# A change to a kernel

A Trainium2 kernel in Tile. Each change is traced through the code before it is run; then its result is given, and at the end why.

## The inputs

From the reference program:

~~~python
D_MODEL = 2048
BATCH = 1
SEQ = 256
DEPTH = 1
HEAD_DIM = 128
GRID_W = 64
Q_BLOCK = 128
A_Q_HEADS = 8
A_KV_HEADS = 2
A_GROUP = A_Q_HEADS // A_KV_HEADS
B_HEADS = 8
WIN_ROWS_MAX = 8
WIN_COLS = 16
A_WIDTH = A_Q_HEADS * HEAD_DIM
B_WIDTH = B_HEADS * HEAD_DIM
MIX_WIDTH = A_WIDTH + B_WIDTH
A_KV_WIDTH = A_KV_HEADS * HEAD_DIM
IN_WIDTH = A_WIDTH + 2 * A_KV_WIDTH + 3 * B_WIDTH
D_FF = 4 * D_MODEL
PLE_DIM = 256
ROPE_THETA = 10000.0
ROPE_AXIS_DIM = HEAD_DIM // 2
NORM_EPS = 1e-6
CTX_LEN = 256
D_CONV = D_MODEL // 2
CONV_WIDTH = 31
CONV_PAD = (CONV_WIDTH - 1) // 2
D_HGRN = D_MODEL // 2
HGRN_HEAD_DIM = 128
HGRN_HEADS = D_HGRN // HGRN_HEAD_DIM
HGRN_CHUNK = 64
D_FF_2 = 4 * D_MODEL
N_MOD = 6
EPS = 1e-6
D_IN = 5 * D_HGRN + 2 * D_CONV + 2 * D_MODEL
_drawn_inputs = setup_inputs
def setup_inputs(seed=0):
    out = dict(first_inputs(seed))
    for name, value in second_inputs(seed + 1).items():
        if name != "x":
            out[name + "_2"] = value
    return out
def setup_inputs(seed=0):
    import zlib
    import numpy as np
    out = dict(_drawn_inputs(seed))
    spreads = {}
    factors = {'q_norm': 3.73,
     'k_norm': 3.203,
     'pre_ple_norm': 5.635,
     'ctx_2': 8.0,
     'c_ctx_2': 8.0,
     'b_mod_2': 3.637,
     'norm_pre_mix_2': 5.952,
     'norm_post_mix_2': 7.9,
     'norm_pre_mlp_2': 6.643,
     'norm_post_mlp_2': 7.849,
     'conv_dw_b_2': 64.0,
     'conv_ln_g_2': 64.0,
     'conv_ln_b_2': 200.0,
     'hgrn_lb_logits_2': 8.0,
     'hgrn_norm_g_2': 8.0}
    for name, (base, spread) in spreads.items():
        noise = np.random.default_rng([zlib.crc32(name.encode()), seed]).standard_normal(out[name].shape)
        drawn = base * np.exp(spread * noise) if base else spread * noise
        out[name] = __import__('jax').numpy.asarray(drawn.astype(out[name].dtype))
    for name, factor in factors.items():
        out[name] = (out[name] * factor).astype(out[name].dtype)
    return out
~~~

## The kernel

This version passes the check below. Parts that the changes do not touch are left out, as marked.

~~~python
import math
from collections import deque
from contextlib import ExitStack
import numpy as np
import concourse.bacc as bacc
import concourse.bass as bass
import concourse.tile as tile
from concourse import bass_utils, mybir
from concourse._compat import with_exitstack
F32 = mybir.dt.float32
F32R = mybir.dt.float32r
U8 = mybir.dt.uint8
AF = mybir.ActivationFunctionType
ALU = mybir.AluOpType
AX = mybir.AxisListType
P = 128
T = 256
D = 2048
KT = D // P
FF = 8192
NB = 512
HD = 128
EPS = 1e-6
SCALE = 1.0 / math.sqrt(HD)
NEG = -1.0e30
GRID_W = 64
CONV_W = 31
NRAW = 6
NSPLIT = 4
CREDIT = 1.8
TAILS = (3, 3, 4, 4)
SPLITS = {2: 2, 3: 2, 4: 1}
WARM = 6
AHEAD = 2
CREDIT_A = 1.7
CREDIT_M = 2.2
COST_C = 2.6
VEC_A = (6, 0)
VEC_M = 98
VEC_G = 14
VEC_B = 0
VEC_ORDER = (0, 1, 2, 12, 3, 4, 13, 5, 6, 14, 7, 15, 16, 17, 18, 19, 8, 9, 10, 11, 20, 21, 22, 23)
VEC_C = 0
COLS = {}
def _col_layout():
    off = 0
    for name, n in (
        ("pre_mix_norm", 16), ("pre_mlp_norm", 16), ("pre_ple_norm", 16),
        ("norm_pre_mix_2", 16), ("norm_pre_mlp_2", 16), ("norm_post_mix_2", 16), ("norm_post_mlp_2", 16), ("c_2", 16), ("c_ctx_2", 16),
        ("b_mod_2", 96), ("conv_dw_b_2", 8), ("conv_ln_g_2", 8), ("conv_ln_b_2", 8),
        ("hgrn_norm_g_2", 8), ("hgrn_lb_logits_2", 32), ("conv_dw_w_2", 8 * CONV_W),
    ):
        COLS[name] = (off, n)
        off += n
    return off
NCOLS = _col_layout()
class Lhs:
    def __init__(self):
        self.parts, self.ready = {}, set()
    def put(self, k0, hi, lo):
        for i in range(hi.shape[1]):
            self.parts[k0 + i] = (hi[:, i], lo[:, i])
    def __getitem__(self, kt):
        return self.parts[kt]
class Unit:
    def __init__(self, mode, w, lhs, evac=None, kts=None, first=True, last=True, ps=None, pre=None,
                 half=None, tail=0):
        self.mode, self.w, self.lhs, self.evac = mode, w, lhs, evac
        self.kts = list(kts) if kts is not None else list(range(w.shape[0] // P))
        self.first, self.last, self.pre, self.half, self.tail = first, last, pre, half, tail
        self.ps = ps if ps is not None else {}
@with_exitstack
def tile_two_blocks(ctx: ExitStack, tc: tile.TileContext, a: dict):
    nc = tc.nc
    PS = bass.MemoryType.PSUM
    pool = lambda n, b, **kw: ctx.enter_context(tc.tile_pool(name=n, bufs=b, **kw))
    cp = pool("cp", 1)
    big = pool("big", 6)
    mid = pool("mid", 2)
    tmp = pool("tmp", 4)
    t2p = pool("t2p", 4)
    stp = pool("stp", 16)
    stp2 = pool("stp2", 3)
    drp = pool("drp", 1, space=bass.MemoryType.DRAM)
    vap = pool("vap", 2)
    wp = pool("wp", 1)
    accp = pool("accp", 2, space=PS)
    msp = pool("msp", 4, space=PS)
    ctx.enter_context(tc.manual_schedule())
    act, dve, pool_e, pe = nc.scalar, nc.vector, nc.gpsimd, nc.tensor
    cnt = [0]
    def nm(s):
        cnt[0] += 1
        return f"{s}_{cnt[0]}"
    def slot(dt=F32):
        return big.tile([P, 4096], dt, tag="big", name=nm("big"))
    def slot8(dt=F32):
        return mid.tile([P, 2048], dt, tag="mid", name=nm("mid"))
    def t4(dt=F32):
        return tmp.tile([P, 1024], dt, tag="tmp", name=nm("tmp"))
    def t2():
        return t2p.tile([P, 512], F32, tag="t2", name=nm("t2"))
    def st(n):
        return stp.tile([P, 16], F32, tag="st", name=nm("st"))[:, 0:n]
    def bank():
        return msp.tile([P, 512], F32, tag="ms", name=nm("ms"))
    def lhs16(lhs):
        h, l = slot(F32R), slot(F32R)
        lhs.put(0, h.rearrange("p (k t) -> p k t", t=T), l.rearrange("p (k t) -> p k t", t=T))
        return lhs
    def lhs_pair(lhs, k0, t):
        s = t.rearrange("p (a k t) -> p a k t", a=2, t=T)
        lhs.put(k0, s[:, 0], s[:, 1])
        return s[:, 0], s[:, 1]
    def stt(out, in0, scalar, in1, op0=ALU.mult, op1=ALU.add):
        dve.scalar_tensor_tensor(out, in0, scalar, in1, op0=op0, op1=op1)
    def tt(out, in0, in1, op):
        dve.tensor_tensor(out=out, in0=in0, in1=in1, op=op)
    def ts(out, in0, s1, s2=None, op0=ALU.mult, op1=None):
        if op1 is None:
            dve.tensor_scalar(out, in0, s1, None, op0=op0)
        else:
            dve.tensor_scalar(out, in0, s1, s2, op0=op0, op1=op1)
    def actf(out, in_, func, **kw):
        act.activation(out=out, in_=in_, func=func, **kw)
    def f32(ap):
        return ap.bitcast(F32)
    cols = cp.tile([P, NCOLS], F32, name="cols")
    ident = cp.tile([P, P], F32, name="ident")
    ones = cp.tile([P, P], F32, name="ones")
    hmask = cp.tile([P, 14, 64], U8, name="hmask")
    gain0 = cp.tile([P, 16], F32, name="gain0")
    nhalf = cp.tile([P, 1], F32, name="nhalf")
    modc = cp.tile([P, 128], F32, name="modc")
    silc = cp.tile([P, 32], F32, name="silc")
    lbt = cp.tile([P, 32], F32, name="lbt")
    sblk = cp.tile([P, 64], F32, name="sblk")
    def col(name, i=None):
        o, n = COLS[name]
        return cols[:, o:o + n] if i is None else cols[:, o + i:o + i + 1]
    lanes = {"a": deque(), "b": deque(), "c": deque()}
    credit, rate = [0.0], [CREDIT]
    def run_lane(k):
        q = lanes[k]
        if not q:
            return False
        try:
            credit[0] -= next(q[0]) or 0.0
        except StopIteration:
            q.popleft()
            return run_lane(k)
        return True
    vops = deque()
    def tick():
        credit[0] = max(min(credit[0] + rate[0], rate[0]), -1.5)
        run_lane("a")
        for k in ("c", "b"):
            if credit[0] > 0:
                run_lane(k)
        for _ in range(min(len(vops), 2 + len(vops) // 6)):
            vops.popleft()()
    def flush(ks="acb"):
        while any(run_lane(k) for k in ks):
            pass
    def need(lhs, kt):
        while kt not in lhs.ready:
            assert any(run_lane(k) for k in "acb"), "operand never made"
    def rms_pow(out, ss, n):
        tmpv = st(out.shape[1])
        ts(tmpv, ss, 1.0 / n, EPS, ALU.mult, ALU.add)
        rsqrt(out, tmpv)
    def rsqrt(out, x):
        pool_e.tensor_tensor(out=out, in0=x, in1=nhalf.to_broadcast([P, out.shape[1]]), op=ALU.pow)
    def split_into(lhs, kt, src):
        hi, lo = lhs[kt]
        actf(hi, src, AF.Copy)
        tt(lo, src, f32(hi), ALU.subtract)
    def diag(rs):
        d = stp2.tile([P, P], F32, tag="diag", name=nm("diag"))
        ts(d, ident, rs)
        return d
    def tr_pair(src, pr, lhs, s1, b1=None, rs=None):
        pb = bank().rearrange("p (j t) -> p j t", j=2)
        for h in range(2):
            for j in range(2):
                kt = 2 * pr + j
                o, x = pb[:, j, h * P:(h + 1) * P], src[:, h, kt * P:(kt + 1) * P]
                if rs is None:
                    pe.transpose(o, x, ident)
                else:
                    pe.matmul(o, lhsT=x, rhs=rs[h], start=True, stop=True)
        def evac():
            for j in range(2):
                kt = 2 * pr + j
                hi, lo = lhs[kt]
                if b1 is None:
                    actf(hi, pb[:, j], AF.Copy, scale=s1[:, kt:kt + 1])
                    stt(lo, pb[:, j], s1[:, kt:kt + 1], f32(hi), ALU.mult, ALU.subtract)
                else:
                    actf(hi, pb[:, j], AF.Identity, scale=s1[:, kt:kt + 1], bias=b1[:, kt:kt + 1])
                    y = t2()[:, 0:T]
                    if j == 0:
                        ts(y, pb[:, j], s1[:, kt:kt + 1], b1[:, kt:kt + 1], ALU.mult, ALU.add)
                    else:
                        actf(y, pb[:, j], AF.Identity, scale=s1[:, kt:kt + 1], bias=b1[:, kt:kt + 1])
                    tt(lo, y, f32(hi), ALU.subtract)
                lhs.ready.add(kt)
        return evac
    def tr_pairs(src, lhs, s1, b1=None, rs=None, cost=1.3):
        ev = None
        for pr in range(9):
            if ev is not None:
                ev()
            if pr < 8:
                ev = tr_pair(src, pr, lhs, s1, b1, rs)
            yield cost
    nsl = lambda w, c0: w[:, c0:c0 + NB]
    subs = []
    def add(u):
        for i in range(0, len(u.kts), 2):
            subs.append((u, i, min(2, len(u.kts) - i)))
    raws, his, los, nsplit = {}, {}, {}, [0]
    ring = {n: [wp.tile([P, 2, NB], dt, name=f"w{n}_{i}") for i in range(k)]
            for n, k, dt in (("raw", NRAW, F32), ("hi", NSPLIT, F32R), ("lo", NSPLIT, F32R))}
    def emit_dma(i):
        u, k0, n = subs[i]
        raw = ring["raw"][i % NRAW]
        r0 = u.kts[k0] * P
        nc.sync.dma_start(out=raw[:, 0:n], in_=u.w[r0:r0 + n * P, :].rearrange("(k p) n -> p k n", p=P))
        raws[i] = raw
    def emit_split(i):
        u, k0, n = subs[i]
        raw = raws.pop(i)
        m = nsplit[0] % NSPLIT
        nsplit[0] += 1
        hi, lo = ring["hi"][m], ring["lo"][m]
        actf(hi[:, 0:n], raw[:, 0:n], AF.Copy)
        tt(lo[:, 0:n], raw[:, 0:n], f32(hi[:, 0:n]), ALU.subtract)
        his[i], los[i] = hi, lo
    def emit_vec(i):
        u, k0, n = subs[i]
        u.evac(u, raws.pop(i), k0, n, i % NRAW)
    def emit_mm(i):
        u, k0, n = subs[i]
        if k0 == 0:
            if u.pre is not None:
                u.pre()
            if u.first:
                ps = accp.tile([P, 1024], F32, tag="acc", name=nm("acc"))
                u.ps["t"], u.ps["h"] = ps, [bank() if u.tail else ps[:, 0:NB], ps[:, NB:2 * NB]]
        ps, halves = u.ps["t"], u.ps["h"]
        held.append((his.pop(i), los.pop(i), [u.kts[k0 + j] for j in range(n)]))
        done = k0 + n == len(u.kts)
        tail = u.tail and k0 + 2 * u.tail >= len(u.kts)
        if u.mode == "nat":
            for s in range(2):
                if s == 0:
                    nat_mm(u, halves[s], held[-1:], s)
                elif not tail:
                    nat_mm(u, halves[s], held, s)
                elif done:
                    u.half(halves[0], 0)
                    nat_mm(u, halves[s], held, s)
                    take_more(i, SPLITS[u.tail])
        else:
            hi, lo, kts = held[0]
            for kt in kts:
                need(u.lhs, kt)
            for part, (w, xi) in enumerate(((hi, 0), (lo, 0), (hi, 1))):
                for j, kt in enumerate(kts):
                    x = u.lhs[kt][xi]
                    first = u.first and kt == u.kts[0] and part == 0
                    last = u.last and kt == u.kts[-1] and part == 2
                    for b in range(4):
                        pe.matmul(ps[:, b * T:(b + 1) * T], lhsT=w[:, j, b * P:(b + 1) * P], rhs=x,
                                  start=first and b % 2 == 0, stop=last and b % 2 == 1)
        if not tail or done:
            held.clear()
        if done:
            credit[0] -= 1.2
            if u.half is not None:
                if not tail:
                    u.half(halves[0], 0)
                u.half(halves[1], 1)
            elif u.evac is not None:
                u.evac(ps)
    held = []
    def nat_mm(u, o, parts, s):
        sl = slice(s * P, (s + 1) * P)
        for hi, lo, kts in parts:
            for j, kt in enumerate(kts):
                need(u.lhs, kt)
                xh, xl = u.lhs[kt]
                first, last = u.first and kt == u.kts[0], u.last and kt == u.kts[-1]
                pe.matmul(o, lhsT=xh[:, sl], rhs=hi[:, j], start=first, stop=False)
                pe.matmul(o, lhsT=xh[:, sl], rhs=lo[:, j], start=False, stop=False)
                pe.matmul(o, lhsT=xl[:, sl], rhs=hi[:, j], start=False, stop=last)
    rows = lambda ap: ap.rearrange("(s p) d -> p s d", p=P)
    H = {"x": slot().rearrange("p (s d) -> p s d", s=2), "dram": a["x"][0]}
    h, xin = H["x"], rows(a["x"][0])
    def spill():
        H["dram"] = drp.tile([T, D], F32, name=nm("xs"))
        pool_e.dma_start(out=rows(H["dram"]), in_=H["x"])
    def reload():
        H["x"] = slot().rearrange("p (s d) -> p s d", s=2)
        pool_e.dma_start(out=H["x"], in_=rows(H["dram"]))
    def load_x(b):
        sl = slice(b * T, (b + 1) * T)
        nc.sync.dma_start(out=h[:, :, sl], in_=xin[:, :, sl])
    nc.scalar.dma_start(out=ident, in_=a["ident"])
    dve.memset(ones, 1.0)
    warm = bank()
    nc.scalar.dma_start(out=gain0, in_=a["cols"][:, 0:16])
    actf(silc, ones[:, 0:32], AF.Copy)
    for i in range(WARM):
        pe.matmul(warm[:, 0:P], lhsT=ones, rhs=ones, start=True, stop=True)
    dve.memset(nhalf, -0.5)
    lhs_in = lhs16(Lhs())
    def rowtile(dst, src, n):
        pool_e.dma_start(out=dst, in_=src.rearrange("(o n) -> o n", o=1).to_broadcast([P, n]))
    rstd0 = cp.tile([P, 2], F32, name="rstd0")
    rstd1 = cp.tile([P, 2], F32, name="rstd1")
    att = slot()
    qaT = att[:, 0:2048].rearrange("p (h t) -> p h t", h=8)
    kaT = att[:, 2048:2560].rearrange("p (h t) -> p h t", h=2)
    va = att[:, 2560:3072].rearrange("p (s c) -> p s c", s=2)
    tabs = att[:, 3072:4096].rearrange("p (k s d) -> p k s d", k=4, s=2)
    def start_task():
        ss = st(8)
        def squares(b):
            for s in range(2):
                actf(t2(), h[:, s, b * NB:(b + 1) * NB], AF.Square, accum_out=ss[:, s * 4 + b:s * 4 + b + 1])
# ... lines 333 to 345 left out
    def prep_task():
# ... lines 347 to 379 left out
        yield 1.0
    lanes["a"].append(start_task())
    lanes["b"].append(prep_task())
    mixT = lhs16(Lhs())
    def ev_scaled(dst, ps, rstd):
        while "rstd0" not in S:
            assert run_lane("a")
        for s in range(2):
            actf(dst[:, s], ps[:, s * NB:(s + 1) * NB], AF.Copy, scale=rstd[:, s:s + 1])
# ... lines 389 to 415 left out
    def tr_heads(nat, c0, nh, dstT, key):
        yield 0.0
        for p0 in range(0, nh, 2):
            pb = bank().rearrange("p (j t) -> p j t", j=2)
            for j in range(2):
                for s in range(2):
                    c = c0 + (p0 + j) * HD
                    pe.transpose(pb[:, j, s * P:(s + 1) * P], nat[:, s, c:c + HD], ident)
            actf(dstT[:, p0:p0 + 2], pb, AF.Copy)
            if p0 + 2 >= nh:
                S[key] = True
            yield 0.0
    def heads_task(hs, keys):
        n = len(hs)
        pt, ptT = {}, {}
        while any(k not in S for k in keys):
            yield 0.0
        for i in range(n + 2):
            if i >= 2:
                kt, _, _, v, _ = hs[i - 2]
                po = bank()[:, 0:T]
                w = ptT.pop(i - 2)
                for ks in range(2):
                    pe.matmul(po, lhsT=v[:, ks], rhs=w[:, ks], start=ks == 0, stop=ks == 1)
                split_into(mixT, kt, po)
                mixT.ready.add(kt)
            if 1 <= i <= n:
                w = pt.pop(i - 1)
                pb = bank().rearrange("p (k t) -> p k t", k=2)
                for ks in range(2):
                    for s in range(2):
                        pe.transpose(pb[:, ks, s * P:(s + 1) * P], w[:, s, ks * P:(ks + 1) * P], ident)
                wT = t2().rearrange("p (k t) -> p k t", k=2)
                actf(wT, pb, AF.Copy)
# ... lines 450 to 473 left out
    def ev_qa(u):
        def f(ps):
            nat = t4().rearrange("p (s c) -> p s c", s=2)
            ev_scaled(nat, ps, rstd0)
            lanes["c"].append(norm_rope_task(nat, 0, 4, 0, qaT[:, 4 * u:4 * u + 4], ("q", u)))
        return f
    def ev_kva(ps):
        nat = t4().rearrange("p (s c) -> p s c", s=2)
        ev_scaled(nat, ps, rstd0)
        dve.tensor_copy(va, nat[:, :, 256:512])
        lanes["c"].append(norm_rope_task(nat, 0, 2, 2, kaT, "ka"))
        lanes["b"].append(heads_task([(i, qaT[:, i], kaT[:, i // 4], va[:, :, (i // 4) * HD:(i // 4 + 1) * HD], None)
                                      for i in range(8)], [("q", 0), ("q", 1), "ka"]))
    grp = {}
    def ev_b(g, which):
        def f(ps):
            if which == 0:
                while g == 1 and ("heads", 0) not in S:
                    assert run_lane("c") or run_lane("b")
                s = slot()
                grp[g] = dict(q=s[:, 0:1024].rearrange("p (h t) -> p h t", h=4),
# ... lines 495 to 509 left out
            if which == 2:
                ev_scaled(gd["v"], ps, rstd0)
                for hh in range(4):
                    tt(gd["b"][:, hh], gd["b"][:, hh], gd["m"], ALU.add)
                lanes["b"].append(heads_task([(8 + 4 * g + i, gd["q"][:, i], gd["k"][:, i],
                                               gd["v"][:, :, i * HD:(i + 1) * HD], gd["b"][:, i]) for i in range(4)],
                                             [(g, 0), (g, 1)]))
                return
            nat = t4().rearrange("p (s c) -> p s c", s=2)
            ev_scaled(nat, ps, rstd0)
            lanes["c"].append(tr_heads(nat, 0, 4, gd["q" if which == 0 else "k"], (g, which)))
        return f
    w_o = a["w_o"][0]
    S = {}
    def new_mix():
        S["mix"] = slot().rearrange("p (s d) -> p s d", s=2)
        S["ss"] = st(8)
    def sq_gain(nb, s, src, after, scale=None):
# ... lines 528 to 541 left out
    def sq_gain_later(nb, s, src, scale=None):
        def task():
            yield 0.0
            sq_gain(nb, s, src, None, scale)
            yield 0.6
        lanes["a"].append(task())
    def set_blocks(mix, last=None):
        S["blk"] = [mix[:, :, nb * NB:(nb + 1) * NB] for nb in range(4)]
        if last is not None:
            S["blk"][3] = last
    def ev_mix(nb, after=None):
        def f(ps, s):
            if nb == 0 and s == 0:
                new_mix()
                set_blocks(S["mix"])
            sq_gain(nb, s, ps, after)
        return f
    def resid_rs(s):
        while ("part", s) not in S:
            assert run_lane("a")
        part, q, q2 = S.pop(("part", s))
        s1, rs = st(1), st(1)
        ts(s1, S["ss"][:, s * 4 + 3:s * 4 + 4], q2, part, ALU.mult, ALU.add)
        rsqrt(rs, s1)
        if q is not None:
            tt(rs, rs, q, ALU.mult)
        return rs
    def upd(rs, b, s, dst=None):
        x = H["x"][:, s, b * NB:(b + 1) * NB]
        stt(x if dst is None else dst, S["blk"][b][:, s], rs, x, ALU.mult, ALU.add)
    def reload_proj():
        E["e"] = slot().rearrange("p (s d) -> p s d", s=2)
        pool_e.dma_start(out=E["e"], in_=rows(E["dram"]))
    def after_resid(lhs, gcol, rstd_out, then, wait):
        def f(s):
            rs = resid_rs(s)
            if s == 0:
                for b in range(4):
                    upd(rs, b, s)
            else:
                lhs16(lhs)
                upd(rs, 0, s)
                upd(rs, 1, s)
                lanes["a"].append(task(rs))
        def task(rs):
            x = H["x"]
# ... lines 588 to 613 left out
    def after_mod(lhs, sc0, sh0, dst, gname, tail=True):
        ss, dg = st(8), []
        def sums(s, b):
            sl = slice(b * NB, (b + 1) * NB)
            actf(t2(), H["x"][:, s, sl], AF.Square, scale=D ** -0.5, accum_out=ss[:, s * 4 + b:s * 4 + b + 1])
        def rstd(s):
            part, s1, rs = st(1), st(1), st(1)
            dve.tensor_reduce(out=part, in_=ss[:, s * 4:s * 4 + 3], axis=AX.X, op=ALU.add)
            ts(s1, ss[:, s * 4 + 3:s * 4 + 4], part, EPS, ALU.add, ALU.add)
            rsqrt(rs, s1)
            dg.append(diag(rs))
        def update(s, rs):
            for b in range(4):
                upd(rs, b, s)
                if tail:
                    sums(s, b)
            if not tail:
                yield 2.6
                for b in range(4):
                    sums(s, b)
                    if b % 2 == 1:
                        yield 0.3
            rstd(s)
        def first():
            yield from update(0, resid_rs(0))
            mk_scale(dst, sc0, gname)
        def f(s):
            if s == 0:
                if tail:
                    deque(first(), 0)
            else:
                lhs16(lhs)
                lanes["a" if tail else "b"].append(task(resid_rs(1)))
        def task(rs):
            if not tail:
# ... lines 649 to 664 left out
    def load_row(src, nb):
        t = t2()
        rowtile(t, src[nb * NB:(nb + 1) * NB], NB)
        S["gain", nb] = t
    u_lhs = Lhs()
    psA, psB = {}, {}
    def mlp(w_up, w_dn, lhs, pre_last, after, tail, scale=None):
# ... lines 672 to 674 left out
            def f(ps):
                if u == 0:
                    chunks[c] = lhs_pair(dl[c // 2], 8 * (c % 2), slot(F32R))
                hi, lo = (z[:, 4 * u:4 * u + 4] for z in chunks[c])
                r = t4()
                actf(r, ps, AF.Relu)
                actf(r, r, AF.Square)
                rv = r.rearrange("p (k t) -> p k t", t=T)
                actf(hi, rv, AF.Copy)
                tt(lo, rv, f32(hi), ALU.subtract)
                k0 = 8 * (c % 2) + 4 * u
                dl[c // 2].ready.update(range(k0, k0 + 4))
            return f
        def ev_dn(d, nb):
            def f(ps):
                if d == 0 and nb == 0:
                    new_mix()
                pv = ps.rearrange("p (s c) -> p s c", s=2)
                dst = S["mix"][:, :, nb * NB:(nb + 1) * NB]
                if d == 0:
                    actf(dst, pv, AF.Copy)
                else:
                    tt(dst, dst, pv, ALU.add)
            return f
        def ev_last(nb):
            def f(ps, s):
                if nb == 3 and s == 0:
                    set_blocks(S["mix"], t4().rearrange("p (s c) -> p s c", s=2))
                elif nb == 0 and s == 0:
                    set_blocks(S["mix"])
                dst = S["mix"][:, s, nb * NB:(nb + 1) * NB]
                tt(dst, dst, ps, ALU.add)
                if nb < 3:
                    sq_gain_later(nb, s, dst, scale)
                else:
                    sq_gain(nb, s, dst, after, scale)
            return f
        def up(c):
            return [Unit("T", nsl(w_up, c * 1024 + u * NB), lhs, ev_up(c, u))
                    for u in range(2)]
        def down(d):
            wd = w_dn[d * 2048:(d + 1) * 2048, :]
            if d < 3:
                return [Unit("nat", nsl(wd, nb * NB), dl[d], ev_dn(d, nb)) for nb in range(4)]
            return [Unit("nat", nsl(wd, nb * NB), dl[d], pre=pre_last(nb), half=ev_last(nb), tail=tail if nb == 3 else 0)
                    for nb in range(4)]
# ... lines 721 to 723 left out
    def ev_vec(blk, with_ctx, st_):
        def f(u, raw, k0, n, slot_):
            def op(j, kt, c):
                def g():
                    if kt == 0 and c == 0:
                        st_["acc"] = vap.tile([P, 1024], F32, tag="vacc", name=nm("vacc")).rearrange(
                            "p (c n) -> p c n", c=2)
                    acc = st_["acc"][:, c]
                    sc = silc[:, c * 16 + kt:c * 16 + kt + 1]
                    if kt == 0:
                        ts(acc, raw[:, j], sc)
                    else:
                        stt(acc, raw[:, j], sc, acc)
                    if kt == 15 and c == int(with_ctx):
                        lanes["a"].append(finish_vec(blk, with_ctx, st_["acc"]))
                g.slot = slot_
                return g
# ... lines 741 to 762 left out
    def gate_row_task(c0, nb):
        dg = t2()
        for j in range(4):
            ts(dg[:, j * P:(j + 1) * P], ident, modc[:, c0 + nb * 4 + j:c0 + nb * 4 + j + 1])
        S["gain", nb] = t2()
        yield 0.5
        yield 0.0
        pb = bank()
        for j in range(4):
            pe.matmul(pb[:, j * P:(j + 1) * P], lhsT=ones, rhs=dg[:, j * P:(j + 1) * P], start=True, stop=True)
        actf(S["gain", nb], pb, AF.Copy)
        yield 0.0
# ... lines 775 to 781 left out
    def add_mixed(units, n):
        steps = [(u, i, min(2, len(u.kts) - i)) for u in units for i in range(0, len(u.kts), 2)]
        done = 0
        for k, step in enumerate(steps):
            subs.append(step)
            while done < n * (k + 1) // len(steps):
                subs.append(vec_all.pop(0))
                done += 1
    def silu_c():
        cc = cols[:, COLS["c_2"][0]:COLS["c_2"][0] + 32]
        actf(silc, cc, AF.Sigmoid)
        tt(silc, silc, cc, ALU.mult)
# ... lines 794 to 805 left out
    pre_units.append(Unit("nat", nsl(w_o, 512), mixT, half=ev_mix(1), kts=range(12, 16), first=False, ps=psB))
    pre_units.append(Unit("nat", nsl(w_o, 1024), mixT, half=ev_mix(2), pre=lambda: (reload(), row_o(2)(), lanes["b"].append(p_task()))))
    pre_units.append(Unit("nat", nsl(w_o, 1536), mixT, pre=row_o(3), tail=TAILS[0],
                          half=ev_mix(3, after_resid(u_lhs, col("pre_mlp_norm"), rstd1, spill, 2))))
    p_lhs = Lhs()
    E = {}
# ... lines 812 to 825 left out
    def ev_proj(nb):
        def f(ps):
            if nb == 0:
                E["e"] = slot().rearrange("p (s d) -> p s d", s=2)
            actf(E["e"][:, :, nb * NB:(nb + 1) * NB], ps.rearrange("p (s c) -> p s c", s=2), AF.Copy)
            if nb == 3:
                E["dram"] = drp.tile([T, D], F32, name=nm("ps"))
                pool_e.dma_start(out=rows(E["dram"]), in_=E["e"])
                del E["e"]
        return f
# ... lines 836 to 840 left out
    def mk_scale(dst, sc0, gname):
        stt(dst, modc[:, sc0:sc0 + 16], 1.0, col(gname), ALU.add, ALU.mult)
# ... lines 843 to 856 left out
    def ctx_task():
        cn = slot().rearrange("p (s d) -> p s d", s=2)
        pool_e.dma_start(out=cn, in_=a["ctx_2"][0].rearrange("(s p) d -> p s d", p=P))
        while any(("vec", b) not in S for b in range(8)):
            yield 0.0
        mk_scale(s_m, 16, "norm_pre_mix_2")
# ... lines 863 to 871 left out
    C = {}
    def lb_col(d, hd):
        return lbt[:, d * 8 + hd:d * 8 + hd + 1], lbt[:, 16 + d * 8 + hd:16 + d * 8 + hd + 1]
    def forget(f, ps, d, g):
        actf(f, ps, AF.Sigmoid)
        for i in range(4):
            lb, omlb = lb_col(d, 4 * g + i)
            fi = f[:, i * T:(i + 1) * T]
            ts(fi, fi, omlb, lb, ALU.mult, ALU.add)
# ... lines 881 to 913 left out
    def ev_ctx(g, which):
        def f(ps):
            if which == 0:
                C[g] = t4().rearrange("p (s c) -> p s c", s=2)
                actf(C[g], ps.rearrange("p (s c) -> p s c", s=2), AF.Copy)
                return
            ft = t4()
            forget(ft, ps, which - 1, g)
            lanes["b"].append(ctx_state_task(g, which - 1, ft))
        return f
    ctx_units = [Unit("nat" if k == 0 else "T", nsl(w2, 1024 * k + NB * g), c_lhs, ev_ctx(g, k))
                 for g in range(2) for k in range(3)]
    rate_at = {}
    def set_rate(r):
        rate_at[len(subs)] = r
# ... lines 929 to 932 left out
    for u in pre_units[9:13]:
        add(u)
    set_rate(CREDIT)
    add_mixed(pre_units[13:-1], VEC_A[1])
    add(pre_units[-1])
    for u in proj_units:
        add(u)
    rstd2 = cp.tile([P, 2], F32, name="rstd2")
    def before_ple(nb):
        def f():
            load_row(a["post_mlp_norm"][0], nb)
            if nb == 0:
                lanes["b"].append(ctx_task())
        return f
    def before_gate(nb):
        def f():
            load_row(a["post_ple_norm"][0], nb)
        return f
    g_lhs = Lhs()
    mlp1 = mlp(a["w_up"][0], a["w_down"][0], u_lhs, before_ple,
               after_resid(g_lhs, col("pre_ple_norm"), rstd2, reload_proj, 3), TAILS[1], rstd1)
    for u in mlp1[:2]:
        add(u)
    add_mixed(mlp1[2:-1], VEC_M)
    for u in [mlp1[-1], *ctx_units[:3]]:
        add(u)
    def ev_gate(nb):
        def f(ps, s):
            if s == 0:
                E["s"] = t4().rearrange("p (s c) -> p s c", s=2)
                if nb == 0:
                    while "e" not in E:
                        assert run_lane("a")
                    S["mix"] = E.pop("e")
                    S["ss"] = st(8)
                    set_blocks(S["mix"])
                elif nb == 3:
                    set_blocks(S["mix"], E["s"])
            sg = E["s"][:, s]
            actf(sg, ps, AF.Sigmoid, scale=rstd2[:, s:s + 1])
            dst = S["mix"][:, s, nb * NB:(nb + 1) * NB]
            tt(dst, dst, sg, ALU.mult)
            if nb < 3:
                sq_gain_later(nb, s, dst)
            else:
                sq_gain(nb, s, dst, after_gate)
        return f
    w_gate = a["w_ple_gate"][0]
    add_mixed([Unit("nat", nsl(w_gate, nb * NB), g_lhs, half=ev_gate(nb), pre=before_gate(nb)) for nb in range(4)], VEC_G)
    after_gate = after_mod(x_lhs, 16, 0, s_m, "norm_pre_mix_2", tail=False)
    add_mixed(ctx_units[3:], VEC_C)
    u_T = Lhs()
    V = {}
    def cwt(b, j):
        o = COLS["conv_dw_w_2"][0] + b * CONV_W + j
        return cols[:, o:o + 1]
    def ev_cg(g):
        def f(ps):
            V["sig"] = t4()
            actf(V["sig"], ps, AF.Sigmoid)
        return f
    def ev_cv(g):
        def f(ps):
            if g == 0:
                s = slot()
                V["pad"] = s[:, 0:1504].rearrange("p (b r c) -> p b r c", b=4, r=4)
                V["co"] = s[:, 2048:4096].rearrange("p (b t) -> p b t", b=8)
                pool_e.memset(s[:, 0:1504], 0.0)
                tt(s[:, 0:1504].rearrange("p (r c) -> p r c", c=94)[:, :, 15:79],
                   ps.rearrange("p (r c) -> p r c", c=64), V["sig"].rearrange("p (r c) -> p r c", c=64), ALU.mult)
                lanes["c"].append(conv_h_task())
            else:
                V["uv"] = t4().rearrange("p (b t) -> p b t", b=4)
                tt(V["uv"], ps.rearrange("p (b t) -> p b t", b=4), V["sig"].rearrange("p (b t) -> p b t", b=4), ALU.mult)
                lanes["c"].append(conv_v_task())
        return f
    def conv_h_task():
        co, pad = V["co"], V["pad"]
        for j in range(CONV_W):
            for b in range(4):
                o = co[:, b].rearrange("p (r c) -> p r c", c=64)
                src = pad[:, b, :, j:j + 64]
                if j == 0:
                    ts(o, src, cwt(b, j), col("conv_dw_b_2", b), ALU.mult, ALU.add)
                else:
                    stt(o, src, cwt(b, j), o, ALU.mult, ALU.add)
            yield 1.6
    def conv_v_task():
        co, uv = V["co"], V["uv"]
        for dr in (0, 1, -1, 2, -2, 3, -3):
            n = (4 - abs(dr)) * 64
            o0, i0 = (0, dr * 64) if dr > 0 else (-dr * 64, 0)
            for b in range(4):
                o, u = co[:, 4 + b, o0:o0 + n], uv[:, b, i0:i0 + n]
                if dr == 0:
                    ts(o, u, cwt(4 + b, 15), col("conv_dw_b_2", 4 + b), ALU.mult, ALU.add)
                else:
                    stt(o, u, cwt(4 + b, 15 + dr), o, ALU.mult, ALU.add)
            yield 1.2
        yield from conv_ln_task()
    def conv_ln_task():
        co = V["co"]
        pm = bank()[:, 0:T]
        for b in range(8):
            pe.matmul(pm, lhsT=ones, rhs=co[:, b], start=b == 0, stop=b == 7)
        yield 0.0
        pmb = pm.rearrange("p (o t) -> p o t", o=1).to_broadcast([P, 4, T])
        for q in range(2):
            stt(co[:, 4 * q:4 * q + 4], pmb, -1.0 / 1024, co[:, 4 * q:4 * q + 4], ALU.mult, ALU.add)
        sq = [t4().rearrange("p (b t) -> p b t", b=4) for _ in range(2)]
        for q in range(2):
            actf(sq[q], co[:, 4 * q:4 * q + 4], AF.Square)
        yield 2.4
        pv = bank()[:, 0:2]
        for s in range(2):
            for b in range(8):
                pe.matmul(pv[:, s:s + 1], lhsT=sq[b // 4][:, b % 4, s * P:(s + 1) * P], rhs=ones[:, 0:1],
                          start=b == 0, stop=b == 7)
        rs = st(2)
        rms_pow(rs, pv, 1024)
        rt = t2()[:, 0:T]
        for s in range(2):
            ts(rt[:, s * P:(s + 1) * P], ones, rs[:, s:s + 1])
        yield 0.4
        pr = bank()[:, 0:T]
        for s in range(2):
            pe.matmul(pr[:, s * P:(s + 1) * P], lhsT=rt[:, s * P:(s + 1) * P], rhs=ident, start=True, stop=True)
        yield 0.0
        prb = pr.rearrange("p (o t) -> p o t", o=1).to_broadcast([P, 4, T])
        uh, ul = lhs_pair(u_T, 0, slot(F32R))
        for q in range(2):
            z = co[:, 4 * q:4 * q + 4]
            tt(z, z, prb, ALU.mult)
            for b in range(4 * q, 4 * q + 4):
                ts(co[:, b], co[:, b], col("conv_ln_g_2", b), col("conv_ln_b_2", b), ALU.mult, ALU.add)
            yield 1.9
            sg = t4().rearrange("p (b t) -> p b t", b=4)
            actf(sg, z, AF.Sigmoid)
            tt(z, z, sg, ALU.mult)
            yield 1.1
            hi, lo = uh[:, 4 * q:4 * q + 4], ul[:, 4 * q:4 * q + 4]
            actf(hi, z, AF.Copy)
            tt(lo, z, f32(hi), ALU.subtract)
            u_T.ready.update(range(4 * q, 4 * q + 4))
            yield 1.1
    hg_T = Lhs()
    R = {}
    def ev_hg(g, which):
        def f(ps):
            if which == "i":
                r = slot().rearrange("p (k c) -> p k c", k=4)
                R[g] = dict(f=r[:, 0:2], q=r[:, 2], v=r[:, 3].rearrange("p (s c) -> p s c", s=2))
                actf(R[g]["v"], ps.rearrange("p (s c) -> p s c", s=2), AF.Copy)
            elif which == "f":
                forget(R[g]["f"][:, 0], ps, 0, g)
            elif which == "b":
                forget(R[g]["f"][:, 1], ps, 1, g)
            elif which == "g":
                gs = t4()
                actf(gs, ps, AF.Sigmoid)
                tt(gs, gs, ps, ALU.mult)
                R[g]["g"] = gs.rearrange("p (s h c) -> p s h c", s=2, h=4)
            else:
                sg = t4()
                actf(sg, ps, AF.Sigmoid)
                stt(R[g]["q"], ps, HD ** -0.5, sg, ALU.mult, ALU.mult)
                lanes["b"].append(hgrn_task(g))
        return f
    def hgrn_task(g):
        r = R[g]
        f, q, v = r["f"], r["q"], r["v"]
        qk = slot().rearrange("p (k h t) -> p k h t", k=4, h=4)
        tk = slot8()[:, 0:1024] if g == 0 else t4()
        tb = tk.rearrange("p (e t) -> p e t", e=8)
        ks = tk.rearrange("p (h t) -> p h t", h=4)
        sc = q.rearrange("p (s h t) -> p s h t", s=2, h=4)
        xx = f[:, 0].rearrange("p (d h t) -> p d h t", d=2, h=4)
        on = [f[:, 1, 512 * s:512 * s + 512].rearrange("p (h c) -> p h c", h=4) for s in range(2)]
        q3 = q.rearrange("p (h t) -> p h t", h=4)
        f4 = f.rearrange("p d (h t) -> p d h t", h=4)
        Qf, Kb, Kf, Qb = (qk[:, i] for i in range(4))
        flat = lambda x: x.rearrange("p h t -> p (h t)")
        ts(flat(Kf), f[:, 0], -1.0, 1.0, ALU.mult, ALU.add)
        ts(flat(Kb), f[:, 1], -1.0, 1.0, ALU.mult, ALU.add)
        yield 1.2
        tt(flat(ks), flat(Kf), flat(Kb), ALU.add)
        tt(flat(Qf), q, f[:, 0], ALU.mult)
        yield 2.2
        tt(flat(Qb), q, f[:, 1], ALU.mult)
        yield 1.1
        yield 0.0
        pd = [bank().rearrange("p (h t) -> p h t", h=4) for _ in range(2)]
        for s in range(2):
            for i in range(4):
                sl = slice(s * P, (s + 1) * P)
                pe.matmul(pd[s][:, i], lhsT=ks[:, i, sl], rhs=q3[:, i, sl], start=True, stop=True)
        yield 1.1
        idb = ident.rearrange("p (o t) -> p o t", o=1).to_broadcast([P, 4, P])
        for s in range(2):
            tt(sc[:, s], pd[s], idb, ALU.mult)
        yield 1.2
        cur = f.rearrange("p d (h t) -> p (d h) t", h=4)
        nxt = tb
        m, lev = 1, 0
        while m < 128:
            nb_ = 64 // m
            pss = []
            for d in range(2):
                pb = bank()
                pbv = pb.rearrange("p (s h t) -> p s h t", s=2, h=4)
                K_, Q_ = (Kf, Qf) if d == 0 else (Kb, Qb)
                for s in range(2):
                    for i in range(4):
                        sl = slice(s * P, (s + 1) * P)
                        rhs = Q_[:, i, sl].rearrange("p (j o m) -> p j o m", o=2, m=m)[:, :, 1 - d]
                        pe.matmul(pbv[:, s, i].rearrange("p (j m) -> p j m", m=m), lhsT=K_[:, i, sl], rhs=rhs,
                                  start=True, stop=True)
                pss.append(pb)
            yield 0.0
            n = 256 // m
            tv = cur[:, :, 0:n].rearrange("p e (j o) -> p e j o", o=2)
            for kk, o_x, o_t in ((0, 1, 0), (2, 0, 1)):
                if kk == 2:
                    yield 1.3
                for e in range(2):
                    x = qk[:, kk + e].rearrange("p h (j o m) -> p h j o m", o=2, m=m)[:, :, :, o_x]
                    t_ = tv[:, 4 * e:4 * e + 4, :, o_t:o_t + 1].to_broadcast([P, 4, n // 2, m])
                    tt(x, x, t_, ALU.mult)
            dst = nxt[:, :, 0:n // 2]
            tt(dst, tv[:, :, :, 0], tv[:, :, :, 1], ALU.mult)
            yield 1.3 + 1.0 / m
            for d in range(2):
                dv = sc.rearrange("p s h (j o m) -> p (s h) j o m", o=2, m=m)[:, :, :, 1 - d]
                mk = hmask[:, 2 * lev + d].rearrange("p (o t) -> p o t", o=1).to_broadcast([P, 8, 64])
                dve.copy_predicated(dv, mk.rearrange("p e (j m) -> p e j m", m=m),
                                    pss[d].rearrange("p (e j m) -> p e j m", e=8, m=m))
            yield 1.2
            yield 0.0
            cur, nxt = nxt, (f.rearrange("p d (h t) -> p (d h) t", h=4) if lev % 2 == 0 else tb)
            m *= 2
            lev += 1
        for d in range(2):
            pb = bank().rearrange("p (h t) -> p h t", h=4)
            K_, Q_ = (Kf, Qf) if d == 0 else (Kb, Qb)
            ss_, tt_ = (slice(0, P), slice(P, T)) if d == 0 else (slice(P, T), slice(0, P))
            for i in range(4):
                pe.matmul(pb[:, i], lhsT=K_[:, i, ss_], rhs=Q_[:, i, tt_], start=True, stop=True)
            actf(xx[:, d], pb, AF.Copy)
        yield 0.0
        tt(Qf[:, :, P:T], Qf[:, :, P:T], cur[:, 0:4, 0:1].to_broadcast([P, 4, P]), ALU.mult)
        tt(Qb[:, :, 0:P], Qb[:, :, 0:P], cur[:, 4:8, 1:2].to_broadcast([P, 4, P]), ALU.mult)
        yield 1.2
        s0 = S0["t"]
        for s in range(2):
            po = bank().rearrange("p (h c) -> p h c", h=4)
            for i in range(4):
                hh = 4 * g + i
                vs = slice(i * P, (i + 1) * P)
                sl = slice(s * P, (s + 1) * P)
                pe.matmul(po[:, i], lhsT=sc[:, s, i], rhs=v[:, s, vs], start=True, stop=False)
                pe.matmul(po[:, i], lhsT=xx[:, 1 - s, i], rhs=v[:, 1 - s, vs], start=False, stop=False)
                pe.matmul(po[:, i], lhsT=Qf[:, i, sl], rhs=s0[:, 0, hh], start=False, stop=False)
                pe.matmul(po[:, i], lhsT=Qb[:, i, sl], rhs=s0[:, 1, hh], start=False, stop=True)
            yield 0.0
            ss, rs = st(4), st(4)
            jk = t2().rearrange("p (h c) -> p h c", h=4)
            for i in range(4):
                actf(jk[:, i], po[:, i], AF.Square, accum_out=ss[:, i:i + 1])
            rms_pow(rs, ss, HD)
            for i in range(4):
                stt(on[s][:, i], po[:, i], rs[:, i:i + 1], r["g"][:, s, i], ALU.mult, ALU.mult)
            yield 1.0
        hh, hl = lhs_pair(hg_T, 4 * g, slot8(F32R))
        for s in range(2):
            pb = bank().rearrange("p (h t) -> p h t", h=4)
            for i in range(4):
                pe.transpose(pb[:, i], on[s][:, i], ident)
            for i in range(4):
                kt = 4 * g + i
                gc = col("hgrn_norm_g_2", kt)
                hi, lo = (z[:, i, s * P:(s + 1) * P] for z in (hh, hl))
                actf(hi, pb[:, i], AF.Copy, scale=gc)
                stt(lo, pb[:, i], gc, f32(hi), ALU.mult, ALU.subtract)
                if s == 1:
                    hg_T.ready.add(kt)
            yield 1.0
    col0 = dict(i=0, f=1024, b=2048, q=3072, g=4096)
    b2 = []
    def hg_units(g):
        return [Unit("nat" if k in "ig" else "T", nsl(w2, col0[k] + NB * g), x_lhs, ev_hg(g, k)) for k in "ifbgq"]
    def conv_units(g):
        return [Unit("T", nsl(w2, 6144 + NB * g), x_lhs, ev_cg(g)), Unit("T", nsl(w2, 5120 + NB * g), x_lhs, ev_cv(g))]
    b2 += conv_units(0) + conv_units(1) + hg_units(0) + hg_units(1)
    y_T = Lhs()
    M = {}
    def ev_sig(ps):
        M["sig"] = t4()
        actf(M["sig"], ps, AF.Sigmoid)
    def ev_pw(nb):
        def f(ps):
            if nb == 0:
                M["y"] = slot().rearrange("p (n c) -> p n c", n=4)
            tt(M["y"][:, nb], M["sig"], ps, ALU.mult)
        return f
    def ev_ho(nb):
        def f(ps):
            if nb == 0:
                M["T"] = [slot(F32R).rearrange("p (k t) -> p k t", t=T) for _ in range(2)]
                y_T.put(0, *M["T"])
            y = M["y"][:, nb]
            tt(M["sig"], M["sig"], ps, ALU.mult)
            tt(y, y, M["sig"], ALU.add)
            yv = y.rearrange("p (k t) -> p k t", t=T)
            hi, lo = (z[:, 4 * nb:4 * nb + 4] for z in M["T"])
            actf(hi, yv, AF.Copy)
            tt(lo, yv, f32(hi), ALU.subtract)
            y_T.ready.update(range(4 * nb, 4 * nb + 4))
        return f
    for nb in range(4):
        b2.append(Unit("T", nsl(w2, 7168 + NB * nb), x_lhs, ev_sig))
        b2.append(Unit("T", nsl(a["conv_pw_w_2"][0], NB * nb), u_T, ev_pw(nb)))
    for nb in range(4):
        b2.append(Unit("T", nsl(w2, 9216 + NB * nb), x_lhs, ev_sig))
        b2.append(Unit("T", nsl(a["hgrn_out_w_2"][0], NB * nb), hg_T, ev_ho(nb)))
    m_lhs = Lhs()
    after_wout = after_mod(m_lhs, 80, 64, s_f, "norm_pre_mlp_2")
    w_out = a["w_out_2"][0]
    def pre_out(nb):
        def f():
            lanes["a"].append(gate_row_task(96, nb))
            if nb == 0:
                reload()
        return f
    out_units = [Unit("nat", nsl(w_out, nb * NB), y_T, half=ev_mix(nb, after_wout if nb == 3 else None), tail=TAILS[2] if nb == 3 else 0,
                      pre=pre_out(nb)) for nb in range(4)]
    add_mixed(b2[:14], VEC_B)
    set_rate(CREDIT_M)
    add_mixed(b2[14:], len(vec_all) - 32)
    set_rate(CREDIT)
    for u in out_units:
        add(u)
    def pre_last2(nb):
        def f():
            lanes["a"].append(gate_row_task(112, nb))
            if nb == 0:
                reload()
        return f
    def after_mlp2(s):
        rs = resid_rs(s)
        ov = rows(a["out"][0])
        for b in range(4):
            sl = slice(b * NB, (b + 1) * NB)
            upd(rs, b, s, S["mix"][:, s, sl])
            if b % 2 == 1:
                sl = slice((b - 1) * NB, (b + 1) * NB)
                (nc.sync if b == 1 else nc.scalar).dma_start(out=ov[:, s, sl], in_=S["mix"][:, s, sl])
    mlp2 = mlp(a["mlp_w1_2"][0], a["mlp_w2_2"][0], m_lhs, pre_last2, after_mlp2, TAILS[3])
    add_mixed(mlp2[:-8], 32)
    for u in mlp2[-8:]:
        add(u)
    prods = [i for i, sub in enumerate(subs) if sub[0].mode != "vec"]
    loaded = taken = 0
    def load_ahead():
        nonlocal loaded
        while loaded < min(taken + NRAW, len(subs)):
            if loaded < 8:
                load_x(loaded)
            while any(v.slot == loaded % NRAW for v in vops):
                vops.popleft()()
            emit_dma(loaded)
            loaded += 1
    def take(end):
        nonlocal taken
        while taken <= end:
            (emit_vec if subs[taken][0].mode == "vec" else emit_split)(taken)
            taken += 1
            load_ahead()
    def take_more(i, n):
        k = prods.index(i)
        m = sum(1 for j in prods if j < taken)
        take(prods[min(m + n, len(prods)) - 1])
    load_ahead()
    for k, i in enumerate(prods):
        if k == 0:
            run_lane("a")
            take(prods[0])
            run_lane("a")
        u = subs[i][0]
        rate[0] = rate_at.get(i, rate[0])
        if k and subs[prods[k - 1]][0].tail and not subs[prods[k - 1]][0] is u:
            need(u.lhs, u.kts[0])
        look = NSPLIT - 1
        if u.tail:
            look -= max(0, u.tail - (len(u.kts) - subs[i][1]) // 2)
        take(prods[min(k + min(look, k + 2), len(prods) - 1)])
        emit_mm(i)
        tick()
    take(len(subs) - 1)
    flush()
def _consts():
    n_freq = 32
# ... lines 1334 to 1360 left out
_DIRECT = (
# ... lines 1362 to 1382 left out
def build(nc, arrs):
    aps = {}
    for n, v in arrs.items():
        aps[n] = nc.dram_tensor(n, v.shape, mybir.dt.from_np(v.dtype), kind="ExternalInput").ap()
    aps["out"] = nc.dram_tensor("out", (1, T, D), F32, kind="ExternalOutput").ap()
    with tile.TileContext(nc) as tc:
        tile_two_blocks(tc, aps)
def kernel(**inputs):
    arrs = _layout(inputs)
    nc = bacc.Bacc("TRN2", target_bir_lowering=False, num_devices=1)
    build(nc, arrs)
    res = bass_utils.run_bass_kernel_spmd(nc, [arrs], core_ids=[0])
    return res.results[0]["out"]
~~~

## The check

Each version is built for the chip and then run in the instruction-level simulator with its race detector on. The run must end, and the outputs must be finite and agree with the reference within bounds. A version can fail by a data race, a semaphore race, a deadlock, NaN or inf, wrong values, a read of memory that it has not written, or a refusal by the build. The simulator fills memory that was never written with NaN and refuses most reads of bytes that still belong to an earlier tile. Tile gives a tile its slot at its first write; tiles of one tag take their slots in the order in which the code first writes them, while other ready work may be reordered; a deadlock over slots is found when the kernel is built. The race detector takes semaphore waits and drains, with what follows from them, as order. Queue order serves between TensorE's matmuls and transposes, except in the row-tile case below; on another engine it does not order a compute instruction's write after an earlier compute instruction's read, whatever the distance. It also counts as data races, when nothing orders them, two engines on one PSUM bank and 32-partition quadrant, reads included; two matmuls from different row tiles of one tiling mode into one bank and quadrant; and two Pool instructions in which different Q7 cores both read or both write the same 16 partitions, the cores being counted from each operand's start partition. A wait on an engine's compute instruction covers its earlier compute instructions. Most reads of SBUF or PSUM bytes last written under another tensor's name are refused, padding included.

## Change 1, to the kernel above

~~~diff
--- before.py
+++ after.py
@@ -27,7 +27,7 @@
 CONV_W = 31
 NRAW = 6
 NSPLIT = 4
-CREDIT = 1.8
+CREDIT = 1.6
 TAILS = (3, 3, 4, 4)
 SPLITS = {2: 2, 3: 2, 4: 1}
 WARM = 6
@@ -138,7 +138,7 @@
     def col(name, i=None):
         o, n = COLS[name]
         return cols[:, o:o + n] if i is None else cols[:, o + i:o + i + 1]
-    lanes = {"a": deque(), "b": deque(), "c": deque()}
+    lanes = {"a": deque(), "b": deque(), "c": deque(), "d": deque()}
     credit, rate = [0.0], [CREDIT]
     def run_lane(k):
         q = lanes[k]
@@ -154,17 +154,17 @@
     def tick():
         credit[0] = max(min(credit[0] + rate[0], rate[0]), -1.5)
         run_lane("a")
-        for k in ("c", "b"):
+        for k in ("c", "b", "d"):
             if credit[0] > 0:
                 run_lane(k)
         for _ in range(min(len(vops), 2 + len(vops) // 6)):
             vops.popleft()()
-    def flush(ks="acb"):
+    def flush(ks="acbd"):
         while any(run_lane(k) for k in ks):
             pass
     def need(lhs, kt):
         while kt not in lhs.ready:
-            assert any(run_lane(k) for k in "acb"), "operand never made"
+            assert any(run_lane(k) for k in "acbd"), "operand never made"
     def rms_pow(out, ss, n):
         tmpv = st(out.shape[1])
         ts(tmpv, ss, 1.0 / n, EPS, ALU.mult, ALU.add)
@@ -1096,7 +1096,7 @@
                 sg = t4()
                 actf(sg, ps, AF.Sigmoid)
                 stt(R[g]["q"], ps, HD ** -0.5, sg, ALU.mult, ALU.mult)
-                lanes["b"].append(hgrn_task(g))
+                lanes["bd"[g]].append(hgrn_task(g))
         return f
     def hgrn_task(g):
         r = R[g]
~~~

### Trace

1. Hunks in order.
 - `CREDIT` goes from 1.8 to 1.6, the starting `rate[0]` and every `set_rate(CREDIT)`.
 - `lanes` gains `"d"`.
 - `tick` tries `("c", "b", "d")`, one step each while `credit[0] > 0`.
 - `flush` and `need` include `d`.
 - `ev_hg(g, "q")` appends `hgrn_task(g)` to `lanes["bd"[g]]`: task 0 stays in `b`, task 1 goes to `d`. The buffers touched are those of `hgrn_task`: tags `big`, `mid`, `tmp`, `t2`, `st` and `ms`.

2. Names and data. Task 1 uses its own `R[1]`, `qk` and `tk`, and writes `hg_T` parts 4..7. `S0["t"]` is only read in the printed body. `"bd"[g]` with g 0 or 1 is a valid index. No operand changes shape or engine, so nothing new is illegal.

3. Does interleaving really happen, or does task 0 finish first? The order is `conv_units(0) + conv_units(1) + hg_units(0) + hg_units(1)`, with `VEC_B = 0`. Each unit has 16 k tiles, so 8 subs and 8 ticks. From q of group 0 to q of group 1 there are 5 units, hence 40 ticks. A tick runs at most one step of `b`.

4. Steps of task 0, counted by yields: six up to the diagonal (1.2, 2.2, 1.1, 0.0, 1.1, 1.2). Seven levels, m = 1, 2, 4 ... 64, have five each (0.0, 1.3, 1.3 + 1/m, 1.2, 0.0), which reaches 41. Then 0.0 is 42 and 1.2 is 43; `po` for s=0 takes 44 and 45, `po` for s=1 takes 46 and 47, and the transposes take 48 and 49. The last matmul reading `Qf`/`Qb` of `qk` comes in call 46, and the last read of `on`, inside `R[0]`, in call 49.

5. The tick in the q0 iteration makes call 1, so at most 40 calls precede the q1 evacuation. Its tick makes call 41, the closing 0.0 of level m = 64. Is credit left for `d`? Call 40 costs 1.2, taking credit from at most 1.6 to 0.4. The finished unit takes 1.2, giving -0.8, and `tick` adds 1.6, giving 0.8. Call 41 costs nothing, so `d` runs. Any backlog in `c` or `b` only leaves task 0 further behind; call 42 also costs 0.0. Task 1 therefore starts before call 46.

6. The first step of task 1 does `qk = slot()` and writes it by `ts(flat(Kf), f[:, 0], -1.0, 1.0, ...)` on the Vector engine. Which `big` slots are held, of the six in `big = pool("big", 6)`?
 - `x_lhs`: two, from `lhs16(lhs)`. They are read later by `Unit("T", nsl(w2, 7168 + NB * nb), x_lhs, ev_sig)` and by the 9216 units.
 - `u_T`: one, `lhs_pair(u_T, 0, slot(F32R))`, read later by the `conv_pw_w_2` units. If the convolution were late, its `V["co"]` slot would be held instead.
 - `R[0]`: one, until call 49.
 - `R[1]`: one, taken at `ev_hg(1, "i")` and read by task 1.
 - `qk` of task 0: one, until call 46.
That is six. The new `qk` is the seventh.

7. Can one of the six free itself without a later Vector instruction? `qk` of task 0 is still updated by `tt(Qf[:, :, P:T], ...)` and then read by the `po` matmuls, all emitted after task 1's `ts`. `R[0]` receives `stt(on[s][:, i], ...)` later still. `x_lhs` and `u_T` are read by matmuls whose weights need later `tt(lo[:, 0:n], ...)` splits on Vector. `R[1]` is the `ts`'s own input. The code runs under `tc.manual_schedule()`, so Vector's stream follows the written order. The `ts` waits for a release that needs instructions behind it on the same queue: a cycle. Formerly one lane ran task 1 after task 0's last read, so both slots came free first.

8. The omitted lines (`after_mod`, `ctx_task`, `norm_mod_task`) could hold further `big` tiles, such as `H["x"]`; that only adds to six. They cannot remove any of the six, whose creation and later reads are printed.

9. Other pools. `tmp` (4): both `R[g]["g"]` tiles, task 1's `tk` and one transient tile make four, which fits. `mid`: task 0's `lhs_pair` is reached before task 1's, so the written order survives. `ms` (4): task 1's `pd` or `pss` pair plus one or two banks of task 0 fits; a lane `a` bank in addition would be tight, in hidden code.

10. `CREDIT` alone moves only the emission pace. `need` and `flush` drain all four lanes, so nothing is left unemitted.

11. The fault met first is the seventh `big` tile against six slots, certain on the printed schedule and found when the kernel is built. The `ms` pressure is only possible and comes behind it. The forecast is a slot deadlock.

Verdict before the run: it deadlocks (chance of passing: 6 in 100).

### Result

The version deadlocked.

~~~text
DeadlockException: Deadlock detected!
Tile big_584_14224 (needed by I-14226, InstTensorScalarPtr from kernel.py::123) is waiting for a slot of tag 'big' of pool 'big' (bufs=6); all of that tag's slots are held by big_466_10326, big_467_10327, big_540_12206, big_552_12815, big_558_13119, big_565_13279.
If the tiles on a line above must be live at the same time, raise bufs= for their tag or give some of them another tag.
  line 1393, in kernel: build(nc, arrs)
  line 1388, in build: with tile.TileContext(nc) as tc:
~~~

## Trying a fix

Steps 6 and 7 found it: `big_584` is task 1's `qk`, refused at `ts` while all six `big` slots are held. Task 1 must wait in lane `d` until task 0's last `po` matmuls are emitted; a seventh 16 KiB slot would overfill SBUF.

~~~diff
--- before.py
+++ after.py
@@ -1102,4 +1102,6 @@
         r = R[g]
         f, q, v = r["f"], r["q"], r["v"]
+        while g == 1 and not R[0].get("qk_read"):
+            yield 0.0
         qk = slot().rearrange("p (k h t) -> p k h t", k=4, h=4)
         tk = slot8()[:, 0:1024] if g == 0 else t4()
@@ -1194,4 +1196,5 @@
                 pe.matmul(po[:, i], lhsT=Qf[:, i, sl], rhs=s0[:, 0, hh], start=False, stop=False)
                 pe.matmul(po[:, i], lhsT=Qb[:, i, sl], rhs=s0[:, 1, hh], start=False, stop=True)
+            r["qk_read"] = s == 1
             yield 0.0
             ss, rs = st(4), st(4)
~~~

Every read of task 0's `qk` now precedes task 1's first write, so the slot comes free without a later instruction, and the last steps of task 0 still interleave. `M["y"]` then needs the slot of `R[0]`: task 0 has about eight calls left after q1 and sixteen ticks before that write. Lane `b` is drained before `d`, so the wait cannot spin forever. What remains is the effect of the lower `CREDIT` on later, partly hidden phases. Chance of passing: 85 in 100.

The patched version passed the check.

The run confirms that holding task 1 back until the last reads of `qk` removes the deadlock; nothing was run on a chip. The patch cures the fault and gives up only the overlap of about five calls of task 0. `CREDIT` at 1.6 and lane `d` stay, neither tested alone. The forecast's "sixteen ticks before that write" is false: the `conv_pw_w_2` units have 8 k tiles, so it is twelve, counting the tick of the q1 iteration. At least nine calls of task 0, 41 to 49, remain from that tick on, and twelve still covers nine.

## Why change 1 failed

The rule comes from `big = pool("big", 6)`: a seventh tile of tag `big` gets its slot only when an earlier one is released, and that release must need no instruction written later on the queue that waits for it. Before the change the single lane `b` protected these lines: task 1's first write followed task 0's last read, so `qk` and `R[0]` came free first.

On a chip. The build stops while the instructions are being ordered, so no program exists and nothing reaches a chip.

The trace in hindsight. The forecast was right, by the true cause. Steps 5 to 7 decided it. Recounted: 40 calls before the q evacuation of group 1, 6 + 35 = 41 yields after the levels, `qk` read until call 46, `on` until 49, credit 0.4, -0.8, 0.8. Step 8 rested on left-out lines; the message lists exactly six holders. It prints names only, so their roles are inferred; they carry the shared counter of `nm`, and counting the printed tile calls back from 584 fits `R[1]` at 565. The `ms` pressure of step 9 was not met in the patched version, where task 1 starts no earlier than call 46 of task 0; for the version as changed it stays open.

To carry over. When a change lets two generator tasks run interleaved that used to run one after the other, count the tiles of each tag live at each tile's first write in either task. Where they exceed the tag's slots and the code runs under `tc.manual_schedule()`, check that the release which the write waits for needs, directly or through other engines, neither that write nor an instruction written later on that write's engine.
